# A change to a kernel

A Trainium2 kernel in Tile for eight cores. Each change is traced through the code before it is run; then its result is given, and at the end why.

## The inputs

From the reference program:

~~~python
D_MODEL = 1024
BATCH = 1
SEQ = 256
DEPTH = 2
CHUNK = 64
N_A_LAYERS = DEPTH // 2
N_B_LAYERS = DEPTH - N_A_LAYERS
HEAD_DIM = 64
SB_HEADS = D_MODEL // HEAD_DIM
SB_BLOCK = 128
SW_Q_HEADS = D_MODEL // HEAD_DIM
SW_KV_HEADS = max(1, SW_Q_HEADS // 8)
SW_WINDOW = 128
SW_WINDOW_CHUNKS = SW_WINDOW // CHUNK
ROPE_THETA = 10000.0
N_GROUPS = 4
EXPERTS_PER_GROUP = 8
TOP_K_IN_GROUP = 2
EXPERT_FF = D_MODEL // 2
RMS_EPS = 1e-6
NEG_INF = -1e30
kernel_name = "yoco_stickbreak_swa_sink_hmoe"
_drawn_inputs = setup_float32
def setup_float32(seed: int = 0) -> dict:
    key = jax.random.key(0)
    ks = jax.random.split(key, 20)
    f32 = jnp.float32
    D, NA, NB, L = D_MODEL, N_A_LAYERS, N_B_LAYERS, DEPTH
    G, Eg, F = N_GROUPS, EXPERTS_PER_GROUP, EXPERT_FF
    def nrm(k, shape, scale):
        return jax.random.normal(k, shape, f32) * scale
    def gain(k, shape):
        return 1.0 + 0.02 * jax.random.normal(k, shape, f32)
    sb_w = SB_HEADS * HEAD_DIM
    q_w = SW_Q_HEADS * HEAD_DIM
    kv_w = 2 * SW_KV_HEADS * HEAD_DIM
    return {
        "x": jax.random.normal(ks[0], (BATCH, SEQ, D), f32),
        "a_norm": gain(ks[1], (NA, D)),
        "a_w_qkv": nrm(ks[2], (NA, D, 3 * sb_w), D ** -0.5),
        "a_w_o": nrm(ks[3], (NA, sb_w, D), sb_w ** -0.5),
        "kv_norm": gain(ks[4], (D,)),
        "kv_w": nrm(ks[5], (D, kv_w), D ** -0.5),
        "b_norm": gain(ks[6], (NB, D)),
        "b_w_q": nrm(ks[7], (NB, D, q_w), D ** -0.5),
        "b_sinks": nrm(ks[8], (NB, SW_Q_HEADS), 0.5),
        "b_w_o": nrm(ks[9], (NB, q_w, D), q_w ** -0.5),
        "ffn_norm": gain(ks[10], (L, D)),
        "moe_w_group": nrm(ks[11], (L, D, G), D ** -0.5),
        "moe_b_group": nrm(ks[12], (L, G), 0.01),
        "moe_w_router": nrm(ks[13], (L, D, G, Eg), D ** -0.5),
        "moe_b_router": nrm(ks[14], (L, G, Eg), 0.01),
        "moe_w_gate": nrm(ks[15], (L, G, Eg, D, F), D ** -0.5),
        "moe_w_up": nrm(ks[16], (L, G, Eg, D, F), D ** -0.5),
        "moe_w_down": nrm(ks[17], (L, G, Eg, F, D), F ** -0.5),
        "final_norm": gain(ks[18], (D,)),
    }
def setup_float32(seed=0):
    import zlib
    import numpy as np
    out = dict(_drawn_inputs(seed))
    spreads = {}
    factors = {'kv_norm': 3.284,
     'b_norm': 7.267,
     'b_sinks': 8.0,
     'moe_b_router': 3.561,
     'final_norm': 2.909}
    for name, (base, spread) in spreads.items():
        noise = np.random.default_rng([zlib.crc32(name.encode()), seed]).standard_normal(out[name].shape)
        drawn = base * np.exp(spread * noise) if base else spread * noise
        out[name] = __import__('jax').numpy.asarray(drawn.astype(out[name].dtype))
    for name, factor in factors.items():
        out[name] = (out[name] * factor).astype(out[name].dtype)
    return out
def setup_inputs():
    return {k: jnp.asarray(v).astype(jnp.bfloat16) for k, v in setup_float32(0).items()}
~~~

## The kernel

This version passes the check below.

~~~python
import numpy as np
import ml_dtypes
from concourse import mybir
import concourse.bass as bass
BF = mybir.dt.bfloat16
F32 = mybir.dt.float32
FR = mybir.dt.float32r
ALU = mybir.AluOpType
ACT = mybir.ActivationFunctionType
AX = mybir.AxisListType
A8 = ("core_a", "core_b", "hbm")
NEG = -1.0e30
EPS = 1e-6
def input_shard_spec():
    return {
        "a_w_o": (None, A8, None),
        "b_w_o": (None, A8, None),
        "moe_w_gate": (None, None, A8, None, None),
        "moe_w_up": (None, None, A8, None, None),
        "moe_w_down": (None, None, A8, None, None),
    }
def _constants():
    p = np.arange(128)
    f = {}
    inv = 10000.0 ** (-np.arange(32, dtype=np.float64) / 32.0)
    ang = np.arange(256)[None, :] * inv[p % 32][:, None]
    f["cos"] = np.cos(ang)
    f["sin"] = np.sin(ang)
    fo, cols = {}, []
    o = 0
    for k, v in f.items():
        fo[k] = (o, v.shape[1])
        o += v.shape[1]
        cols.append(np.asarray(v, np.float32))
    fm = np.ascontiguousarray(np.concatenate(cols, 1), np.float32)
    b = {}
    b["ident"] = np.eye(128)
    b["g4"] = ((p[:, None] % 32) == (p[None, :] % 32)) / 1024.0
    b["iota1"] = np.broadcast_to(np.arange(1, 33)[None, :], (128, 32))
    b["ntri"] = -(p[:, None] >= p[None, :]).astype(np.float32)
    b["nones"] = -np.ones((128, 128))
    b["mask"] = np.where(p[:, None] < p[None, :], 0.0, NEG)
    tri = np.zeros((128, 128))
    for t in range(32):
        tri[t, :] = (t < (p % 32)).astype(np.float32)
    b["tri32"] = tri
    on = np.zeros((128, 128))
    on[:32] = 1.0
    b["ones32"] = on
    sel = np.zeros((128, 128))
    for j in range(4):
        sel[j, 32 * j:32 * j + 32] = 1.0
    b["sel4"] = sel
    selh = np.zeros((128, 128))
    selh[0, :64] = 1.0
    selh[1, 64:] = 1.0
    b["selh"] = selh
    bo, cols = {}, []
    o = 0
    for k, v in b.items():
        bo[k] = (o, v.shape[1])
        o += v.shape[1]
        cols.append(np.asarray(v, np.float32))
    bm = np.ascontiguousarray(np.concatenate(cols, 1).astype(ml_dtypes.bfloat16))
    return fm, fo, bm, bo
NW = 14
ENG = (mybir.EngineType.PE, mybir.EngineType.Activation, mybir.EngineType.DVE, mybir.EngineType.Pool, mybir.EngineType.SP)
TAGS = {}
for _tag, _names in {
    "t_xt": "xt P0 wrp P1", "t_vpad": "vpad xgT0 qbd xgT1",
    "t_dg": "dg hh0 dg1 hh1", "t_rB": "rB hT0 hsT hT1", "t_ez0": "ez0 sg0 sg1", "t_ez1": "ez1 ye0 rt1q ye1",
    "t_spl0": "spl0 pw0 rt2q pw1", "t_spl1": "spl1 rB1", "t_wT0": "wT0 xnT0 rt1k xnT1",
    "t_wT1": "wT1 jk", "t_qT": "qT rt2k", "t_kT": "kT kr", "t_wo": "wo0 wo1", "t_oh": "oh xb0 p1 xb1",
    "t_ol": "ol pwT0 pn pwT1 fo", "t_junk": "junk kvh",
}.items():
    for _n in _names.split():
        TAGS[_n] = _tag
def kernel(tc, ins, outs):
    nc = tc.nc
    V, S, G, T = nc.vector, nc.scalar, nc.gpsimd, nc.tensor
    fm, fo, bm, bo = _constants()
    fdram = nc.inline_tensor(fm, name="kc_f32")
    bdram = nc.inline_tensor(bm, name="kc_bf16")
    ds = bass.ds
    x = ins["x"]
    wqkv = ins["a_w_qkv"]
    pid_p = nc.gpsimd.partition_id()
    pid_s = nc.sync.partition_id()
    pid_v = nc.vector.partition_id()
    pid_a = nc.scalar.partition_id()
    import contextlib
    with contextlib.ExitStack() as st:
        cp = st.enter_context(tc.sbuf_pool(name="const", bufs=1))
        wp = st.enter_context(tc.sbuf_pool(name="wts", bufs=1))
        act_pool = st.enter_context(tc.sbuf_pool(name="act", bufs=1))
        xp = st.enter_context(tc.sbuf_pool(name="exch", bufs=1))
        pp = st.enter_context(tc.psum_pool(name="ps", bufs=1))
        class sp:
            @staticmethod
            def tile(shape, dt, name):
                return act_pool.tile(shape, dt, name=name, tag=TAGS.get(name, name))
        def psA(shape=(128, 512), dt=F32):
            return pp.tile(list(shape), dt, name="psA", tag="A", bufs=4)
        def psB(shape=(128, 512), dt=F32):
            return pp.tile(list(shape), dt, name="psB", tag="B", bufs=2)
        def psC(shape=(128, 512), dt=F32):
            return pp.tile(list(shape), dt, name="psC", tag="C", bufs=2)
        yr1 = xp.tile([128, 8, 256], FR, name="yr1")
        xa_ = xp.tile([128, 8, 256], BF, name="xa")
        ca = [xp.tile([128, 8, 32], F32, name=f"ca{l}") for l in range(2)]
        yr_ = xp.tile([128, 8, 256], BF, name="yr")
        ys_ = xp.tile([128, 8, 256], BF, name="ys")
        xa, yr, ys, hsa, fin = [xa_] * 2, [yr_] * 3, [ys_] * 3, yr1, xa_
        hsa4 = yr1[:].rearrange("p r c -> p (r c)").rearrange("p (b r c) -> p b r c", b=2, r=8)
        rsa = xp.tile([128, 8, 4], F32, name="rsa")
        shared = [rsa, yr1, xa_, ca[0], ca[1], yr_]
        cc = st.enter_context(tc.collective(
            replica_groups=[list(range(8))], shared_outs=[t[:] for t in shared], sems=14))
        nsem = [0]
        def allgather(dst, src):
            s = cc.sems[nsem[0]]
            nsem[0] += 1
            inc = cc.remote_dma_broadcast_einops(dst, src, remote_sem=s, repeat="R p f -> S p R f")
            cc.wait_inc(s, inc, acquire=[dst])
        def alltoall(dst, src):
            s = cc.sems[nsem[0]]
            nsem[0] += 1
            inc = cc.remote_dma_broadcast_einops(dst, src, remote_sem=s, rearrange="R p S f -> S p R f")
            cc.wait_inc(s, inc, acquire=[dst])
        st.enter_context(tc.manual_schedule())
        S.preload_act_table_set("natural_log_exp_and_others")
        xt = sp.tile([128, 2, 1024], BF, name="xt")
        xv = x[0].rearrange("(a p) f -> p a f", p=128)
        nc.sync.dma_start(out=xt[:, 0, :], in_=xv[:, 0, :])
        nc.sync.dma_start(out=xt[:, 1, :], in_=xv[:, 1, :])
        cb = cp.tile([128, bm.shape[1]], BF, name="cb")
        nc.scalar.dma_start(out=cb[:, 0:128], in_=bdram[:, 0:128])
        g24 = cp.tile([24, 128], BF, name="g24")
        nc.scalar.dma_start(out=g24[0:8, :], in_=ins["a_norm"][0].rearrange("(k c) -> k c", k=8))
        wb = wp.tile([128, 3, 8, 128], BF, name="wb", tag="w", bufs=NW)
        for i in range(3):
            nc.sync.dma_start(out=wb[:, i],
                              in_=wqkv[0][:, ds(pid_s * 128 + i * 1024, 128)].rearrange("(k p) c -> p k c", p=128))
        nc.sync.dma_start(out=cb[:, 128:], in_=bdram[:, 128:])
        def CF(k):
            o, n = fo[k]
            return cf[:, o:o + n]
        def CB(k):
            o, n = bo[k]
            return cb[:, o:o + n]
        w_qk = wp.tile([128, 2, 8, 128], FR, name="w_qk", tag="w", bufs=NW)
        w_v = wp.tile([128, 8, 128], FR, name="w_v", tag="w", bufs=NW)
        xT = wp.tile([128, 8, 256], FR, name="xT", tag="w", bufs=NW)
        wo0 = sp.tile([128, 1024], BF, name="wo0")
        nc.sync.dma_start(out=wo0[:], in_=ins["a_w_o"][0])
        g12 = cp.tile([4, 3, 256], BF, name="g12")
        bias = cp.tile([1, 2, 36], BF, name="bias")
        wrg = cp.tile([128, 2, 4, 8], BF, name="wrg")
        wrr = cp.tile([128, 2, 4, 64], BF, name="wrr")
        sink2 = cp.tile([2, 1], BF, name="sink2")
        xr = cp.tile([128, 256], BF, name="xr")
        for j in range(4):
            nc.sync.dma_start(out=xr[32 * j:32 * j + 32, :], in_=x[0][ds(pid_s * 32, 32), 256 * j:256 * j + 256])
        small = []
        def sm(out, in_):
            small.append(lambda: nc.sync.dma_start(out=out, in_=in_))
        for l in range(2):
            sm(wrg[:, l], ins["moe_w_group"][l].rearrange("(j p b) c -> p j (b c)", b=2, p=128))
            sm(wrr[:, l], ins["moe_w_router"][l].rearrange("(j p b) g e -> p j (b g e)", b=2, p=128))
            if l == 0:
                sm(g12[:, 0:2, :], ins["ffn_norm"][:, :].rearrange("l (j c) -> j l c", j=4))
                sm(bias[:, :, 0:4], ins["moe_b_group"][:, :].unsqueeze(0))
                sm(bias[:, :, 4:36], ins["moe_b_router"][:].rearrange("l g e -> l (g e)").unsqueeze(0))
        sm(g24[8:16, :], ins["b_norm"][0].rearrange("(k c) -> k c", k=8))
        sm(g24[16:24, :], ins["kv_norm"][:].rearrange("(k c) -> k c", k=8))
        sm(g12[:, 2, :], ins["final_norm"][:].rearrange("(j c) -> j c", j=4))
        sm(sink2[:], ins["b_sinks"][0][ds(pid_s * 2, 2)].unsqueeze(1))
        hist = []
        DEPTH = 4
        SYNC = mybir.DependencyInfo(mybir.DependencyClass.Sync, mybir.DependencyReason.DATA)
        def wdma(out, in_, after=()):
            i = nc.sync.dma_start(out=out, in_=in_)
            ii = getattr(i, "ins", i)
            if len(hist) >= DEPTH:
                tc.add_manual_dep(ii, hist[-DEPTH].name, SYNC, reason="pace")
            for d in after:
                tc.add_manual_dep(ii, getattr(d, "ins", d).name, SYNC, reason="gate")
            hist.append(ii)
        wt = {}
        def moe_loads(l):
            units = []
            def unit(key, shape, sl, in_):
                def go(after=()):
                    if key not in wt:
                        wt[key] = wp.tile(shape, BF, name="w%s%d%d" % key, tag="w", bufs=NW)
                    wdma(wt[key][:, sl], in_, after)
                units.append(go)
            for kind, nm in (("g", "moe_w_gate"), ("u", "moe_w_up")):
                for q in range(4):
                    for g in range(4):
                        unit((kind, l, q), [128, 4, 2, 512], g,
                             ins[nm][l][g, 0, 256 * q:256 * q + 256, :].rearrange("(k p) f -> p k f", p=128))
            for q in range(4):
                for g in range(4):
                    unit(("d", l, q), [128, 4, 1024], g, ins["moe_w_down"][l][g, 0, 128 * q:128 * q + 128, :])
            return units
        for i, go in enumerate(moe_loads(0)):
            if i == 44:
                last0 = []
            if i >= 44:
                last0.append(go)
            else:
                go()
                if i >= 2 and small:
                    small.pop(0)()
        epst = cp.tile([128, 2], F32, name="epst")
        G.memset(epst[:, 0:1], EPS)
        G.memset(epst[:, 1:2], 1.0)
        eps_c, one_c = epst[:, 0:1], epst[:, 1:2]
        vpad = sp.tile([128, 2, 2, 128], FR, name="vpad")
        G.memset(vpad[:].rearrange("p a h c -> p (a h c)").bitcast(F32), 0.0)
        ones_r = cp.tile([128, 128], FR, name="ones_r")
        G.memset(ones_r[:].bitcast(F32), 1.0)
        ntri_r = cp.tile([128, 128], FR, name="ntri_r")
        nones_r = cp.tile([128, 128], FR, name="nones_r")
        G.memset(nones_r[:].bitcast(F32), -1.0)
        ident_r = cp.tile([128, 128], FR, name="ident_r")
        ident_f = cp.tile([128, 128], F32, name="ident_f")
        g4_f = cp.tile([128, 128], F32, name="g4_f")
        gps = psC((128, 24), BF)
        T.transpose(out=gps[:, 0:8], in_=g24[0:8, :], identity=CB("ident")[0:8, 0:8])
        gcol = cp.tile([128, 24], F32, name="gcol")
        V.tensor_copy(gcol[:, 0:8], gps[:, 0:8])
        def late_setup():
            G.tensor_copy(w_v[:], wb[:, 2])
            G.tensor_copy(ident_r[:], CB("ident"))
            G.tensor_copy(ident_f[:], CB("ident"))
            G.tensor_copy(g4_f[:], CB("g4"))
        ss0 = sp.tile([128, 2], F32, name="ss0")
        junk = sp.tile([128, 1024], BF, name="junk")
        S.activation(junk[:], xt[:, 0, :], ACT.Square, accum_out=ss0[:, 0:1])
        V.scalar_tensor_tensor(junk[:], xt[:, 1, :], 1.0, xt[:, 1, :], ALU.mult, ALU.mult, accum_out=ss0[:, 1:2])
        ms0 = sp.tile([128, 2], F32, name="ms0")
        S.activation(ms0[:], ss0[:], ACT.Ln, bias=eps_c, scale=1.0 / 1024)
        rstd0 = sp.tile([128, 2], F32, name="rstd0")
        S.activation(rstd0[:], ms0[:], ACT.Exp, scale=-0.5)
        for kk in range(2):
            pt = psC((128, 4, 256), BF)
            for k4 in range(4):
                k = kk * 4 + k4
                for a in range(2):
                    T.transpose(out=pt[:, k4, 128 * a:128 * a + 128], in_=xt[:, a, 128 * k:128 * k + 128],
                                identity=CB("ident"))
            for k4 in range(4):
                k = kk * 4 + k4
                if k4 % 2 == 0:
                    V.tensor_scalar(xT[:, k, :], pt[:, k4, :], gcol[:, k:k + 1], None, ALU.mult)
                else:
                    S.mul(xT[:, k, :], pt[:, k4, :], gcol[:, k:k + 1])
        V.tensor_copy(w_qk[:, 0], wb[:, 0])
        S.copy(w_qk[:, 1], wb[:, 1])
        late_setup()
        qps = psA()
        for k in range(8):
            T.matmul(qps[:, 0:256], w_qk[:, 0, k, :], xT[:, k, :], start=(k == 0), stop=(k == 7))
        dg = sp.tile([128, 2, 128], FR, name="dg")
        for a in range(2):
            V.tensor_scalar(dg[:, a, :], CB("ident"), rstd0[:, a:a + 1], None, ALU.mult)
        rbp = psB()
        T.matmul(rbp[:, 0:256], ones_r[:], dg[:].rearrange("p a c -> p (a c)"), start=True, stop=True)
        rB = sp.tile([128, 256], F32, name="rB")
        S.copy(rB[:], rbp[:, 0:256])
        qT = sp.tile([128, 256], FR, name="qT")
        V.scalar_tensor_tensor(qT[:], qps[:, 0:256], 0.125, rB[:], ALU.mult, ALU.mult)
        kps = psA()
        for k in range(8):
            T.matmul(kps[:, 0:256], w_qk[:, 1, k, :], xT[:, k, :], start=(k == 0), stop=(k == 7))
        kT = sp.tile([128, 256], FR, name="kT")
        V.tensor_mul(kT[:], kps[:, 0:256], rB[:])
        V.tensor_copy(ntri_r[:], CB("ntri"))
        zp = []
        for h in range(2):
            z = psB()
            hs = slice(64 * h, 64 * h + 64)
            T.matmul(z[:, 0:256], kT[hs, 0:128], qT[hs, :], start=True, stop=False, skip_group_check=True)
            T.matmul(z[:, 256:384], kT[hs, 128:256], qT[hs, 128:256], start=False, stop=False, skip_group_check=True)
            T.matmul(z[:, 0:128], CB("ident"), CB("mask"), start=False, stop=False, skip_group_check=True)
            T.matmul(z[:, 256:384], CB("ident"), CB("mask"), start=False, stop=True, skip_group_check=True)
            zp.append(z)
        vps = psA()
        for a in range(2):
            for k in range(8):
                T.matmul(vps[:, 128 * a:128 * a + 128], xT[:, k, 128 * a:128 * a + 128], w_v[:, k, :],
                         start=(k == 0), stop=(k == 7))
        lzs, spls, wTs = [], [], []
        for h in range(2):
            lz = sp.tile([128, 384], F32, name=f"ez{h}")
            V.tensor_scalar(lz[:], zp[h][:, 0:384], 40.0, None, ALU.min)
            S.activation(lz[:], lz[:], ACT.Exp)
            S.activation(lz[:], lz[:], ACT.Ln, bias=one_c)
            lzs.append(lz)
        for h in range(2):
            z = zp[h]
            spl = sp.tile([128, 384], FR, name=f"spl{h}")
            V.tensor_tensor(spl[:], z[:, 0:384], lzs[h][:], ALU.max)
            T.matmul(z[:, 0:256], ntri_r[:], spl[:, 0:256], start=False, stop=False, skip_group_check=True)
            T.matmul(z[:, 128:256], nones_r[:], spl[:, 256:384], start=False, stop=False, skip_group_check=True)
            T.matmul(z[:, 256:384], ntri_r[:], spl[:, 256:384], start=False, stop=True, skip_group_check=True)
        for a in range(2):
            for h in range(2):
                o_ = vpad[:, a, h, 64 * h:64 * h + 64]
                i_ = vps[:, 128 * a + 64 * h:128 * a + 64 * h + 64]
                if a == 0:
                    S.mul(o_, i_, rstd0[:, a:a + 1])
                else:
                    V.tensor_scalar(o_, i_, rstd0[:, a:a + 1], None, ALU.mult)
        for h in range(2):
            wT = sp.tile([128, 384], FR, name=f"wT{h}")
            S.activation(wT[:], zp[h][:, 0:384], ACT.Exp)
            wTs.append(wT)
        ops = psC()
        for h in range(2):
            T.matmul(ops[:, 0:256], vpad[:, 0, h, :], wTs[h][:, 0:256], start=(h == 0), stop=False,
                     skip_group_check=True)
            T.matmul(ops[:, 128:256], vpad[:, 1, h, :], wTs[h][:, 256:384], start=False, stop=(h == 1),
                     skip_group_check=True)
        oh = sp.tile([128, 256], BF, name="oh")
        S.copy(oh[:], ops[:, 0:256])
        ol = sp.tile([128, 256], BF, name="ol")
        V.tensor_sub(ol[:], ops[:, 0:256], oh[:])
        def out_proj(srcs, wo, dst):
            ev = []
            for sp2 in range(4):
                yp = psA((128, 2, 256))
                for s2 in range(2):
                    s_ = 2 * sp2 + s2
                    for n, src in enumerate(srcs):
                        for j in range(4):
                            T.matmul(yp[32 * j:32 * j + 32, s2, :], src[:, 32 * s_:32 * s_ + 32],
                                     wo[:, 256 * j:256 * j + 256], start=(n == 0), stop=(n == len(srcs) - 1),
                                     tile_position=(0, 32 * j))
                if sp2 % 2 == 0:
                    ev.append(V.tensor_copy(dst[:, 2 * sp2:2 * sp2 + 2, :], yp[:]))
                else:
                    ev.append(S.copy(dst[:, 2 * sp2:2 * sp2 + 2, :], yp[:]))
            return ev[2:]
        ys1 = wp.tile([128, 8, 256], FR, name="ys1", tag="w", bufs=NW)
        out_proj([oh, ol], wo0, ys1)
        for go in last0:
            go()
        l1 = moe_loads(1)
        def emit(n, after=()):
            for k in range(min(n, len(l1))):
                l1.pop(0)(after if k == 0 else ())
        cf = cp.tile([128, fm.shape[1]], F32, name="cf")
        wqb = sp.tile([128, 8, 128], BF, name="wqb")
        kvb = wp.tile([128, 8, 256], BF, name="kvb", tag="w", bufs=NW)
        wcat = sp.tile([128, 8, 576], FR, name="wcat")
        wdma(wqb[:], ins["b_w_q"][0][:, ds(pid_s * 128, 128)].rearrange("(k p) c -> p k c", p=128))
        wdma(kvb[:], ins["kv_w"][:, :].rearrange("(k p) c -> p k c", p=128))
        wdma(cf[:], fdram[:, :])
        wo1 = sp.tile([128, 1024], BF, name="wo1")
        wdma(wo1[:], ins["b_w_o"][0])
        alltoall(yr1[:], ys1[:])
        gain4 = cp.tile([128, 3, 256], BF, name="gain4")
        gp2 = psB()
        T.matmul(gp2[:], CB("sel4")[0:4, :], g12[:, 0:2, :], start=True, stop=True)
        S.copy(gain4[:, 0:2, :].rearrange("p a c -> p (a c)"), gp2[:])
        gp3 = psB()
        T.matmul(gp3[:, 0:256], CB("sel4")[0:4, :], g12[:, 2, :], start=True, stop=True)
        S.copy(gain4[:, 2, :], gp3[:, 0:256])
        skp = psB()
        T.matmul(skp[:, 0:1], CB("selh")[0:2, :], sink2[:], start=True, stop=True)
        skc = cp.tile([128, 2], F32, name="skc")
        S.copy(skc[:, 0:1], skp[:, 0:1])
        S.mul(skc[:, 1:2], skp[:, 0:1], 8.0)
        gps2 = psC((128, 24), BF)
        T.transpose(out=gps2[:], in_=g24[:], identity=CB("ident")[0:24, 0:24])
        V.tensor_copy(gcol[:, 8:24], gps2[:, 8:24])
        gf = cp.tile([128, 2, 4, 2], F32, name="gf")
        gfp = psC((128, 2, 2, 4), BF)
        for l in range(2):
            for b in range(2):
                T.transpose(out=gfp[:, l, b, :], in_=g12[:, l, b::2], identity=CB("ident")[0:4, 0:4])
        V.tensor_copy(gf[:].rearrange("p l j b -> p l b j"), gfp[:])
        wr = cp.tile([128, 2, 4, 2, 36], F32, name="wr")
        biasB = cp.tile([128, 2, 36], F32, name="biasB")
        bp = psB()
        T.matmul(bp[:, 0:72], CB("ones32")[0:1, :], bias[:].rearrange("o l c -> o (l c)"), start=True, stop=True)
        S.copy(biasB[:].rearrange("p l c -> p (l c)"), bp[:, 0:72])
        for l in range(2):
            for c0, n, src in ((0, 4, wrg), (4, 32, wrr)):
                G.tensor_tensor(wr[:, l].rearrange("p j b c -> p (j b) c")[:, :, c0:c0 + n],
                                src[:, l].rearrange("p j (b c) -> p (j b) c", b=2),
                                gf[:, l].rearrange("p j b -> p (j b)").unsqueeze(2).to_broadcast([128, 8, n]), ALU.mult)
        hp = psC()
        T.matmul(hp[:, 0:256], CB("ident"), xr[:], start=True, stop=False, skip_group_check=True)
        for r in range(8):
            T.matmul(hp[:, 0:256], ident_r[:], yr1[:, r, :], start=False, stop=(r == 7), skip_group_check=True)
        def sumsq(hp, nm):
            ssq = sp.tile([128, 1], F32, name=f"ssq{nm}")
            jk = sp.tile([128, 256], F32, name="jk")
            S.activation(jk[:], hp[:, 0:256], ACT.Square, accum_out=ssq[:])
            return ssq
        def rstd(ssq, nm, n=1):
            mp = psB()
            T.matmul(mp[:, 0:1], g4_f[:], ssq[:], start=True, stop=True)
            lnv = sp.tile([128, 1], F32, name=f"lnv{nm}")
            S.activation(lnv[:], mp[:, 0:1], ACT.Ln, bias=eps_c)
            rs = sp.tile([128, n], F32, name=f"rs{nm}")
            S.activation(rs[:], lnv[:].to_broadcast([128, n]), ACT.Exp, scale=-0.5)
            return rs
        def split_hl(h):
            hi = sp.tile([128, 256], BF, name="res_hi")
            S.copy(hi[:], h[:])
            lo = sp.tile([128, 256], BF, name="res_lo")
            V.tensor_sub(lo[:], h[:], hi[:])
            return hi, lo
        def reduce_add(yrt, hl):
            hp = psC()
            for n, t in enumerate(hl):
                T.matmul(hp[:, 0:256], CB("ident"), t[:], start=(n == 0), stop=False)
            for r in range(8):
                T.matmul(hp[:, 0:256], CB("ident"), yrt[:, r, :], start=False, stop=(r == 7))
            return hp
        def route(l, hp):
            ssq = sumsq(hp, f"r{l}")
            h = sp.tile([128, 256], F32, name=f"hr{l}")
            V.tensor_copy(h[:], hp[:, 0:256])
            tp = psC((128, 2, 128))
            T.transpose(out=tp[:, 0, :], in_=h[:, 0::2], identity=ident_f[:])
            rs = rstd(ssq, f"r{l}")
            T.transpose(out=tp[:, 1, :], in_=h[:, 1::2], identity=ident_f[:])
            hT = sp.tile([128, 2, 128], F32, name=f"xnT{l}")
            V.tensor_copy(hT[:], tp[:])
            xb = sp.tile([128, 256], BF, name=f"xb{l}")
            xbi = V.scalar_tensor_tensor(xb[:], h[:], rs[:], gain4[:, l, :], ALU.mult, ALU.mult)
            allgather(xa[l][:], xb[:])
            if l == 1:
                emit(2, [xbi])
            lp = psB()
            for j in range(4):
                for b in range(2):
                    for jj in range(4):
                        T.matmul(lp[32 * jj:32 * jj + 32, 0:36], hT[:, b, 32 * j:32 * j + 32],
                                 wr[:, l, j, b, :], start=(j == 0 and b == 0), stop=(j == 3 and b == 1),
                                 tile_position=(0, 32 * jj), skip_group_check=True)
            L = sp.tile([128, 36], F32, name=f"L{l}")
            V.scalar_tensor_tensor(L[:], lp[:, 0:36], rs[:], biasB[:, l, :], ALU.mult, ALU.add)
            ngm = sp.tile([128, 1], F32, name=f"ngm{l}")
            V.tensor_reduce(ngm[:], L[:, 0:4], AX.X, ALU.max, negate=True)
            eg = sp.tile([128, 4], F32, name=f"eg{l}")
            gs = sp.tile([128, 1], F32, name=f"gs{l}")
            S.activation(eg[:], L[:, 0:4], ACT.Exp, bias=ngm[:], accum_out=gs[:])
            rcg = sp.tile([128, 1], F32, name=f"rcg{l}")
            pen = sp.tile([128, 4], F32, name=f"pen{l}")
            V.tensor_scalar(pen[:], L[:, 0:4], ngm[:], 0.0, ALU.add, ALU.is_lt)
            lm = sp.tile([128, 4, 8], F32, name=f"lm{l}")
            V.scalar_tensor_tensor(lm[:], pen[:].unsqueeze(2).to_broadcast([128, 4, 8]), NEG,
                                   L[:, 4:36].rearrange("p (g e) -> p g e", e=8), ALU.mult, ALU.add)
            lmf = lm[:].rearrange("p g e -> p (g e)")
            m8 = sp.tile([128, 8], F32, name=f"m8{l}")
            V.max(m8[:], lmf)
            nl1 = sp.tile([128, 1], F32, name=f"nl1{l}")
            V.tensor_scalar(nl1[:], m8[:, 0:1], -1.0, None, ALU.mult)
            ee = sp.tile([128, 32], F32, name=f"ee{l}")
            S.activation(ee[:], lmf, ACT.Exp, bias=nl1[:])
            V.reciprocal(rcg[:], gs[:])
            em = sp.tile([128, 32], F32, name=f"em{l}")
            es = sp.tile([128, 1], F32, name=f"es{l}")
            V.scalar_tensor_tensor(em[:], lmf, m8[:, 1:2], ee[:], ALU.is_ge, ALU.mult, accum_out=es[:])
            cwb = sp.tile([128, 32], F32, name=f"cwb{l}")
            rce = sp.tile([128, 1], F32, name=f"rce{l}")
            V.reciprocal(rce[:], es[:])
            cwi = V.tensor_scalar(cwb[:], em[:], rce[:], rcg[:], ALU.mult, ALU.mult)
            hl = split_hl(h)
            S.preload_act_table(ACT.Silu)
            allgather(ca[l][:], cwb[:])
            if l == 1:
                emit(48, [cwi])
            return hl
        def moe(l, dst):
            cav = ca[l][:].rearrange("p r (g e) -> p r g e", e=8)
            cw = sp.tile([128, 8, 4], F32, name=f"cw{l}")
            V.tensor_copy(cw[:].unsqueeze(3), cav[:, :, :, ds(pid_v, 1)])
            mk = sp.tile([128, 8, 4], BF, name=f"mk{l}")
            V.tensor_scalar(mk[:], cw[:], 0.0, None, ALU.is_gt)
            pps = psC()
            T.matmul(pps[:, 0:32], CB("tri32"), mk[:].rearrange("p r e -> p (r e)"), start=True, stop=False,
                     skip_group_check=True)
            for r in range(7):
                n = 7 - r
                T.matmul(pps[:, 4 * (r + 1):32], CB("ones32"), mk[:, r:r + 1, :].to_broadcast([128, n, 4]),
                         start=False, stop=(r == 6), skip_group_check=True)
            pm = sp.tile([128, 32], BF, name=f"pm{l}")
            V.scalar_tensor_tensor(pm[:], pps[:, 0:32], 1.0, mk[:].rearrange("p r e -> p (r e)"), ALU.add, ALU.mult)
            P = sp.tile([128, 8, 128], BF, name=f"P{l}")
            Pe = P[:].rearrange("p r (e c) -> p (r e) c", c=32)
            pmx = sp.tile([128, 1], F32, name=f"pmx{l}")
            xgT = sp.tile([128, 8, 128], BF, name=f"xgT{l}")
            pw = sp.tile([32, 8, 128], BF, name=f"pw{l}")
            pwT = sp.tile([128, 8, 32], BF, name=f"pwT{l}")
            sg = sp.tile([128, 512], F32, name=f"sg{l}")
            hh = sp.tile([128, 512], BF, name=f"hh{l}")
            hT = sp.tile([128, 4, 128], BF, name=f"hT{l}")
            ye = sp.tile([128, 1024], BF, name=f"ye{l}")
            bigf = sp.tile([1, 1], F32, name=f"bigf{l}")
            big = sp.tile([1, 1], mybir.dt.int32, name=f"big{l}")
            regs = []
            def rnd(extra):
                for q in range(2):
                    V.tensor_tensor(Pe[:, 16 * q:16 * q + 16],
                                    pm[:, 16 * q:16 * q + 16].unsqueeze(2).to_broadcast([128, 16, 32]),
                                    CB("iota1").unsqueeze(1).to_broadcast([128, 16, 32]), ALU.is_equal)
                xg = [psA((128, 2, 128)) for _ in range(4)]
                for r in range(8):
                    for b in range(2):
                        for j in range(4):
                            q = slice(32 * j, 32 * j + 32)
                            T.matmul(xg[j][:, b, :], xa[l][q, r, 128 * b:128 * b + 128], P[q, r, :],
                                     start=(r == 0 and b == 0), stop=(r == 7), tile_position=(32 * j, 0),
                                     skip_group_check=True)
                if not extra:
                    V.tensor_reduce(pmx[:], pm[:], AX.X, ALU.max)
                    mxp = psC()
                    T.transpose(out=mxp[0:1, 0:128], in_=pmx[:], identity=ident_f[:])
                for j in range(4):
                    if j % 2 == 0:
                        V.tensor_copy(xgT[:, 2 * j:2 * j + 2, :], xg[j][:])
                    else:
                        S.copy(xgT[:, 2 * j:2 * j + 2, :], xg[j][:])
                if not extra:
                    V.tensor_reduce(bigf[:], mxp[0:1, 0:128], AX.X, ALU.max)
                    V.tensor_scalar(big[:], bigf[:], 15.5, 1.0 / 32, ALU.add, ALU.mult)
                gp_, up_ = psB(), psB()
                def ffn_in(kind, dstp, c0, c1):
                    for k in range(8):
                        t = wt[(kind, l, k // 2)]
                        for e in range(4):
                            T.matmul(dstp[32 * e:32 * e + 32, c0:c1], xgT[:, k, 32 * e:32 * e + 32],
                                     t[:, e, k % 2, c0:c1], start=(k == 0 and c0 == 0), stop=(k == 7),
                                     tile_position=(0, 32 * e), skip_group_check=True)
                eng = V if extra else G
                eng.tensor_tensor(pw[:].rearrange("p r (e c) -> p (r e) c", c=32), Pe[0:32],
                                  cw[0:32].rearrange("p r e -> p (r e)").unsqueeze(2).to_broadcast([32, 32, 32]),
                                  ALU.mult)
                ffn_in("g", gp_, 0, 512)
                S.activation(sg[:, 0:256], gp_[:, 0:256], ACT.Silu)
                S.activation(sg[:, 256:512], gp_[:, 256:512], ACT.Silu)
                pwp = psC((128, 8, 32), BF)
                for r in range(8):
                    T.transpose(out=pwp[:, r, :], in_=pw[:, r, :], identity=CB("ident")[0:32, 0:32])
                V.tensor_copy(pwT[:], pwp[:])
                htp = psC((128, 4, 128), BF)
                for q in range(2):
                    c = slice(256 * q, 256 * q + 256)
                    ffn_in("u", up_, 256 * q, 256 * q + 256)
                    V.tensor_mul(hh[:, c], sg[:, c], up_[:, c])
                for q in range(2):
                    for f in (2 * q, 2 * q + 1):
                        T.transpose(out=htp[:, f, :], in_=hh[:, 128 * f:128 * f + 128], identity=CB("ident"))
                    V.tensor_copy(hT[:, 2 * q:2 * q + 2, :], htp[:, 2 * q:2 * q + 2, :])
                if not extra:
                    regs.append(nc.values_load(big[:], engines=ENG, min_val=0, max_val=8))
                yps = [psB(), psB()]
                for f in range(4):
                    t = wt[("d", l, f)]
                    for q in range(2):
                        for e in range(4):
                            T.matmul(yps[q][32 * e:32 * e + 32, :], hT[:, f, 32 * e:32 * e + 32],
                                     t[:, e, 512 * q:512 * q + 512], start=(f == 0), stop=(f == 3),
                                     tile_position=(0, 32 * e))
                V.tensor_copy(ye[:, 0:512], yps[0][:])
                S.copy(ye[:, 512:1024], yps[1][:])
                ev = []
                for sp2 in range(4):
                    yp = psA((128, 2, 256))
                    for s2 in range(2):
                        for j in range(4):
                            T.matmul(yp[32 * j:32 * j + 32, s2, :], pwT[:, 2 * sp2 + s2, :],
                                     ye[:, 256 * j:256 * j + 256], start=True, stop=True, tile_position=(0, 32 * j))
                    d = dst[:, 2 * sp2:2 * sp2 + 2, :]
                    if extra:
                        V.tensor_add(d, yp[:], d)
                    elif sp2 % 2 == 0:
                        ev.append(V.tensor_copy(d, yp[:]))
                    else:
                        ev.append(S.copy(d, yp[:]))
                return ev[2:]
            ev = rnd(False)
            with tc.If(regs[0] > 1):
                with tc.For_i(1, regs[0], 1, hint_engines=list(ENG)) as _:
                    V.tensor_scalar(pm[:], pm[:], 32.0, None, ALU.subtract)
                    rnd(True)
            S.preload_act_table_set("natural_log_exp_and_others")
            return ev
        hl0 = route(0, hp)
        e3 = moe(0, ys[0])
        alltoall(yr[0][:], ys[0][:])
        emit(7, e3)
        wq_r, wq2, wk_r, wk2, vw_r = (wcat[:, :, a:b] for a, b in
                                      ((0, 128), (128, 256), (256, 384), (384, 512), (512, 576)))
        gk = gcol[:, 16:24].unsqueeze(2).to_broadcast([128, 8, 64])
        kvh = sp.tile([128, 8, 2, 64], BF, name="kvh")
        V.tensor_tensor(wq_r, wqb[:], gcol[:, 8:16].unsqueeze(2).to_broadcast([128, 8, 128]), ALU.mult)
        G.tensor_copy(kvh[:], kvb[:].rearrange("p k (s c) -> p k s c", s=2)[:, :, :, ds((pid_p // 4) * 64, 64)])
        V.tensor_tensor(wk_r[:, :, 0:64], kvh[:, :, 0, :], gk, ALU.mult)
        G.tensor_tensor(vw_r, kvh[:, :, 1, :], gk, ALU.mult)
        def halves(t, n):
            v = t.rearrange("p k (h s i) -> p k h s i", s=2, i=32)
            return v[:, :, 0:n, 0, :], v[:, :, 0:n, 1, :]
        (qa, qb), (qa2, qb2) = halves(wq_r, 2), halves(wq2, 2)
        for h in range(2):
            S.mul(qa2[:, :, h], qb[:, :, h], -1.0)
            S.copy(qb2[:, :, h], qa[:, :, h])
        G.tensor_copy(wk_r[:, :, 64:128], wk_r[:, :, 0:64])
        S.mul(wk2[:, :, 0:32], wk_r[:, :, 32:64], -1.0)
        S.copy(wk2[:, :, 32:64], wk_r[:, :, 0:32])
        G.tensor_copy(wk2[:, :, 64:128], wk2[:, :, 0:64])
        qbd = sp.tile([128, 4, 2, 64], FR, name="qbd")
        G.memset(qbd[:].rearrange("p a h c -> p (a h c)").bitcast(F32), 0.0)
        hp = reduce_add(yr[0], hl0)
        ssq = sumsq(hp, "a1")
        h1 = sp.tile([128, 256], F32, name="h1")
        V.tensor_copy(h1[:], hp[:, 0:256])
        tp = psC((128, 2, 128))
        T.transpose(out=tp[:, 0, :], in_=h1[:, 0:128], identity=ident_f[:])
        rs1 = rstd(ssq, "a1", 4)
        T.transpose(out=tp[:, 1, :], in_=h1[:, 128:256], identity=ident_f[:])
        hsT = sp.tile([128, 2, 128], FR, name="hsT")
        V.tensor_copy(hsT[:, 0, :], tp[:, 0, :])
        allgather(hsa4[:, 0], hsT[:, 0, :])
        allgather(rsa[:], rs1[:])
        e4 = V.tensor_copy(hsT[:, 1, :], tp[:, 1, :])
        allgather(hsa4[:, 1], hsT[:, 1, :])
        emit(18, [e4])
        hl1 = split_hl(h1)
        def hblk(k):
            j, b = k % 4, k // 4
            return hsa4[:, b, :, 32 * j:32 * j + 32]
        def kmap(k):
            return 2 * (k % 4) + k // 4
        dg1 = sp.tile([32, 8, 32], FR, name="dg1")
        V.tensor_tensor(dg1[:], ident_f[0:32, 0:32].unsqueeze(1).to_broadcast([32, 8, 32]),
                        rsa[0:32, :, 0:1].to_broadcast([32, 8, 32]), ALU.mult)
        qp, kp, v1p = psA(), psA(), psA()
        rbp = psB()
        def proj(bh):
            for o, c, w_ in ((kp, 0, wk_r), (kp, 256, wk2), (qp, 0, wq_r), (qp, 256, wq2), (v1p, 0, vw_r)):
                m = 64 if o is v1p else 128
                for k in range(4 * bh, 4 * bh + 4):
                    T.matmul(o[0:m, c:c + 256], w_[:, kmap(k), :], hblk(k), start=(k == 0 and c == 0),
                             stop=(k == 7), skip_group_check=True)
        proj(0)
        T.matmul(rbp[:, 0:256], ones_r[0:32, :], dg1[:].rearrange("p r t -> p (r t)"), start=True, stop=True)
        rB1 = sp.tile([128, 256], F32, name="rB1")
        S.copy(rB1[:], rbp[:, 0:256])
        V.tensor_mul(CF("cos"), CF("cos"), rB1[:])
        V.tensor_mul(CF("sin"), CF("sin"), rB1[:])
        proj(1)
        def rope(pt, nm):
            t1 = sp.tile([128, 256], F32, name=f"rt1{nm}")
            V.tensor_mul(t1[:], pt[:, 0:256], CF("cos"))
            t2 = sp.tile([128, 256], F32, name=f"rt2{nm}")
            V.tensor_mul(t2[:], pt[:, 256:512], CF("sin"))
            return t1, t2
        t1, t2 = rope(kp, "k")
        kr = sp.tile([128, 256], FR, name="kr")
        G.tensor_add(kr[:], t1[:], t2[:])
        t1, t2 = rope(qp, "q")
        for h in range(2):
            hs = slice(64 * h, 64 * h + 64)
            (V if h == 0 else G).tensor_add(qbd[hs, :, h, :], t1[hs, :].rearrange("p (c q) -> p c q", c=4),
                                            t2[hs, :].rearrange("p (c q) -> p c q", c=4))
        vT = sp.tile([64, 256], BF, name="vT")
        V.tensor_mul(vT[:], v1p[0:64, 0:256], rB1[0:64, :])
        WIN = [0, 0, 64, 128]
        sps = psB((128, 4, 128))
        for c in range(4):
            T.matmul(sps[:, c, :], qbd[:, c].rearrange("p h q -> p (h q)"), kr[:, WIN[c]:WIN[c] + 128],
                     start=True, stop=True)
        vtp = psC((128, 3, 64), BF)
        for wi, w0 in enumerate((0, 64, 128)):
            T.transpose(out=vtp[:, wi, :], in_=vT[:, w0:w0 + 128], identity=CB("ident")[0:64, 0:64])
        v1 = sp.tile([128, 3, 64], BF, name="v1")
        S.copy(v1[:], vtp[:])
        V.memset(sps[:, 0, 64:128], NEG)
        mx = sp.tile([128, 4], F32, name="mx")
        ngm = sp.tile([128, 4], F32, name="ngm1")
        p1 = sp.tile([128, 4, 128], BF, name="p1")
        rsum = sp.tile([128, 4], F32, name="rsum")
        esk = sp.tile([128, 4], F32, name="esk")
        den = sp.tile([128, 4], F32, name="den")
        rden = sp.tile([128, 4], F32, name="rden")
        pn = sp.tile([128, 4, 128], BF, name="pn")
        pTp = psC((128, 4, 128), BF)
        pT = sp.tile([128, 4, 128], BF, name="pT")
        for g in range(2):
            c2 = slice(2 * g, 2 * g + 2)
            V.tensor_reduce(mx[:, c2], sps[:, c2, :], AX.X, ALU.max)
            V.tensor_scalar(ngm[:, c2], mx[:, c2], skc[:, 1:2], -0.125, ALU.max, ALU.mult)
            for c in (2 * g, 2 * g + 1):
                S.activation(p1[:, c, :], sps[:, c, :], ACT.Exp, bias=ngm[:, c:c + 1], scale=0.125,
                             accum_out=rsum[:, c:c + 1])
                if c == 0:
                    continue
                if c % 2 == 1:
                    S.activation(esk[:, c2], ngm[:, c2], ACT.Exp, bias=skc[:, 0:1])
        for g in range(2):
            c2 = slice(2 * g, 2 * g + 2)
            V.tensor_add(den[:, c2], rsum[:, c2], esk[:, c2])
            V.reciprocal(rden[:, c2], den[:, c2])
            for c in (2 * g, 2 * g + 1):
                V.tensor_scalar(pn[:, c, :], p1[:, c, :], rden[:, c:c + 1], None, ALU.mult)
                T.transpose(out=pTp[:, c, :], in_=pn[:, c, :], identity=CB("ident"))
            (V.tensor_copy if g == 0 else S.copy)(pT[:, c2, :], pTp[:, c2, :])
        o1p = psC()
        for c in range(4):
            for h in range(2):
                T.matmul(o1p[64 * h:64 * h + 64, 64 * c:64 * c + 64], v1[:, WIN[c] // 64, :],
                         pT[:, c, 64 * h:64 * h + 64], start=True, stop=True, tile_position=(0, 64 * h))
        oT1 = sp.tile([128, 256], BF, name="oT1")
        S.copy(oT1[:], o1p[:, 0:256])
        e5 = out_proj([oT1], wo1, ys[1])
        alltoall(yr[1][:], ys[1][:])
        emit(7, e5)
        hp = reduce_add(yr[1], hl1)
        hl2 = route(1, hp)
        moe(1, ys[2])
        alltoall(yr[2][:], ys[2][:])
        hp = reduce_add(yr[2], hl2)
        rs2 = rstd(sumsq(hp, "f"), "f")
        fo_ = sp.tile([128, 256], BF, name="fo")
        V.scalar_tensor_tensor(fo_[:], hp[:, 0:256], rs2[:], gain4[:, 2, :], ALU.mult, ALU.mult)
        allgather(fin[:], fo_[:])
        ov = outs[0][0].rearrange("(r t) (j c) -> j t r c", r=8, j=4)
        for j in range(4):
            e = nc.sync if j % 2 == 0 else nc.scalar
            e.dma_start(out=ov[j], in_=fin[32 * j:32 * j + 32, :, :])
~~~

## The check

Each version is built for the chip and then run in the instruction-level simulator with its race detector on. The run must end, and the outputs must be finite and agree with the reference within bounds. A version can fail by a data race, a semaphore race, a deadlock, NaN or inf, wrong values, a read of memory that it has not written, or a refusal by the build. The simulator fills memory that was never written with NaN and refuses most reads of bytes that still belong to an earlier tile. Tile gives a tile its slot at its first write; tiles of one tag take their slots in the order in which the code first writes them, while other ready work may be reordered; a deadlock over slots is found when the kernel is built. The race detector takes semaphore waits and drains, with what follows from them, as order. Queue order serves between TensorE's matmuls and transposes, except in the row-tile case below; on another engine it does not order a compute instruction's write after an earlier compute instruction's read, whatever the distance. It also counts as data races, when nothing orders them, two engines on one PSUM bank and 32-partition quadrant, reads included; two matmuls from different row tiles of one tiling mode into one bank and quadrant; and two Pool instructions in which different Q7 cores both read or both write the same 16 partitions, the cores being counted from each operand's start partition. A wait on an engine's compute instruction covers its earlier compute instructions. Most reads of SBUF or PSUM bytes last written under another tensor's name are refused, padding included.

## Change 1, to the kernel above

~~~diff
--- before.py
+++ after.py
@@ -416,12 +416,18 @@
             lo = sp.tile([128, 256], BF, name="res_lo")
             V.tensor_sub(lo[:], h[:], hi[:])
             return hi, lo
-        def reduce_add(yrt, hl):
+        def fill(n):
+            ft = psA()
+            for _ in range(n):
+                T.matmul(ft[:], CB("ident"), cb[:, 0:512], start=True, stop=True)
+        def residual(hl):
             hp = psC()
             for n, t in enumerate(hl):
-                T.matmul(hp[:, 0:256], CB("ident"), t[:], start=(n == 0), stop=False)
+                T.matmul(hp[:, 0:256], CB("ident"), t[:], start=(n == 0), stop=False, skip_group_check=True)
+            return hp
+        def reduce_add(yrt, hp):
             for r in range(8):
-                T.matmul(hp[:, 0:256], CB("ident"), yrt[:, r, :], start=False, stop=(r == 7))
+                T.matmul(hp[:, 0:256], CB("ident"), yrt[:, r, :], start=False, stop=(r == 7), skip_group_check=True)
             return hp
         def route(l, hp):
             ssq = sumsq(hp, f"r{l}")
@@ -474,12 +480,13 @@
             V.reciprocal(rce[:], es[:])
             cwi = V.tensor_scalar(cwb[:], em[:], rce[:], rcg[:], ALU.mult, ALU.mult)
             hl = split_hl(h)
+            fill(8)
             S.preload_act_table(ACT.Silu)
             allgather(ca[l][:], cwb[:])
             if l == 1:
                 emit(48, [cwi])
             return hl
-        def moe(l, dst):
+        def moe(l, dst, hl):
             cav = ca[l][:].rearrange("p r (g e) -> p r g e", e=8)
             cw = sp.tile([128, 8, 4], F32, name=f"cw{l}")
             V.tensor_copy(cw[:].unsqueeze(3), cav[:, :, :, ds(pid_v, 1)])
@@ -547,11 +554,12 @@
                 ffn_in("g", gp_, 0, 512)
                 S.activation(sg[:, 0:256], gp_[:, 0:256], ACT.Silu)
                 S.activation(sg[:, 256:512], gp_[:, 256:512], ACT.Silu)
-                pwp = psC((128, 8, 32), BF)
+                tpp = psC((128, 768), BF)
+                pwp = tpp[:, 0:256].rearrange("p (r t) -> p r t", t=32)
+                htp = tpp[:, 256:768].rearrange("p (f c) -> p f c", c=128)
                 for r in range(8):
                     T.transpose(out=pwp[:, r, :], in_=pw[:, r, :], identity=CB("ident")[0:32, 0:32])
-                V.tensor_copy(pwT[:], pwp[:])
-                htp = psC((128, 4, 128), BF)
+                V.tensor_copy(pwT[:], pwp)
                 for q in range(2):
                     c = slice(256 * q, 256 * q + 256)
                     ffn_in("u", up_, 256 * q, 256 * q + 256)
@@ -588,14 +596,15 @@
                         ev.append(S.copy(d, yp[:]))
                 return ev[2:]
             ev = rnd(False)
+            hp = residual(hl)
             with tc.If(regs[0] > 1):
                 with tc.For_i(1, regs[0], 1, hint_engines=list(ENG)) as _:
                     V.tensor_scalar(pm[:], pm[:], 32.0, None, ALU.subtract)
                     rnd(True)
             S.preload_act_table_set("natural_log_exp_and_others")
-            return ev
+            return ev, hp
         hl0 = route(0, hp)
-        e3 = moe(0, ys[0])
+        e3, hp = moe(0, ys[0], hl0)
         alltoall(yr[0][:], ys[0][:])
         emit(7, e3)
         wq_r, wq2, wk_r, wk2, vw_r = (wcat[:, :, a:b] for a, b in
@@ -619,7 +628,7 @@
         G.tensor_copy(wk2[:, :, 64:128], wk2[:, :, 0:64])
         qbd = sp.tile([128, 4, 2, 64], FR, name="qbd")
         G.memset(qbd[:].rearrange("p a h c -> p (a h c)").bitcast(F32), 0.0)
-        hp = reduce_add(yr[0], hl0)
+        hp = reduce_add(yr[0], hp)
         ssq = sumsq(hp, "a1")
         h1 = sp.tile([128, 256], F32, name="h1")
         V.tensor_copy(h1[:], hp[:, 0:256])
@@ -651,6 +660,7 @@
                 for k in range(4 * bh, 4 * bh + 4):
                     T.matmul(o[0:m, c:c + 256], w_[:, kmap(k), :], hblk(k), start=(k == 0 and c == 0),
                              stop=(k == 7), skip_group_check=True)
+        fill(7)
         proj(0)
         T.matmul(rbp[:, 0:256], ones_r[0:32, :], dg1[:].rearrange("p r t -> p (r t)"), start=True, stop=True)
         rB1 = sp.tile([128, 256], F32, name="rB1")
@@ -724,11 +734,13 @@
         e5 = out_proj([oT1], wo1, ys[1])
         alltoall(yr[1][:], ys[1][:])
         emit(7, e5)
-        hp = reduce_add(yr[1], hl1)
+        hp = residual(hl1)
+        fill(5)
+        hp = reduce_add(yr[1], hp)
         hl2 = route(1, hp)
-        moe(1, ys[2])
+        _, hp = moe(1, ys[2], hl2)
         alltoall(yr[2][:], ys[2][:])
-        hp = reduce_add(yr[2], hl2)
+        hp = reduce_add(yr[2], hp)
         rs2 = rstd(sumsq(hp, "f"), "f")
         fo_ = sp.tile([128, 256], BF, name="fo")
         V.scalar_tensor_tensor(fo_[:], hp[:, 0:256], rs2[:], gain4[:, 2, :], ALU.mult, ALU.mult)
~~~

### Trace

1. Hunks in diff order.
- `fill(n)` is new: one tag-A PSUM tile, n full-bank matmuls reading `cb[:, 0:512]`.
- `reduce_add` is split. `residual(hl)` allocates the tag-C tile and issues the two identity matmuls; `reduce_add(yrt, hp)` adds the eight received rows. Both gain `skip_group_check=True`.
- `route` gets `fill(8)` after `split_hl`.
- `moe` takes `hl`. `pwp` and `htp` become two views of one tag-C tile `tpp`, (128, 768) bf16.
- `residual(hl)` goes between `rnd(False)` and the `If`, and `moe` returns `ev, hp`.
- The layer-0 callers are adapted; `fill(7)` precedes `proj(0)`.
- In the layer-1 attention tail: `residual(hl1)`, `fill(5)`, `reduce_add`. The last moe is adapted too.
- No semaphore of the collective and no SBUF tag changes.

2. Shapes in `fill`. `cb` holds ident 128, g4 128, iota1 32, ntri 128, nones 128 and more, so columns 0:512 exist. They are written by the two loads `cb[:, 0:128]` and `cb[:, 128:]`. The output is 512 fp32 = 2048 B, one bank. Both operands are bf16 in SBUF with K=128. Each matmul has start and stop set, so each overwrites the last; nothing accumulates and nothing reads `ft`. Repeated PE writes to one bank from the same full-array position are covered by queue order. Legal.

3. Tag A slots (four) around the fills. Can a fill hold a slot that another tile needs while waiting on it?
- `fill(8)` in `route(0)` follows the four `yp` of `out_proj`, each evacuated by VectorE or ScalarE. Its slot frees after a copy that does not depend on the fill. The four `xg` tiles come next; the one sharing the fill's slot needs only the fill to finish.
- `fill(7)` is traced after `qp, kp, v1p = psA(), psA(), psA()`, but a slot is taken at first write. The first writes run ft, kp, qp, v1p: four tiles in four slots, whose earlier holders are moe `yp` tiles that get evacuated. `proj(1)` reuses the same three.
- `fill(5)` comes after the second `out_proj`; `fill(8)` of `route(1)` follows it. Neither waits for a later tile.
No cycle forms on tag A.

4. Row tiles. `xg[j]` is written with `tile_position=(32 * j, 0)`, while `ft` came from the full array in a possibly shared bank. Queue order is not to be relied on across row tiles, so is there another order? The chain is: `fill(8)` on PE, then `pps` matmuls on PE, then VectorE's `pm` from `pps`, then `Pe` from `pm`, then `xg` matmuls reading `P`. VectorE's wait on `pps` covers the earlier fill, and `xg` waits on VectorE. In addition, a full-array matmul and a 32-row tile are not two row tiles of one tiling mode. The `P` dependency closes it. `fill(7)` and `fill(5)` are followed in their slots by K=128 work first.

5. Packing `tpp`. 768 bf16 = 1536 B, inside a 2 KiB bank. `tpp[:, 0:256]` splits into r=8, t=32; `tpp[:, 256:768]` into f=4, c=128. `htp` starts at byte 512 and each transpose output is an even, unit-step run starting on a 4-byte boundary, so no half-word is lost. The Trainium skill says a 2-byte transpose clears `has_written` bits over its bank, not data, and always overwrites. Nothing accumulates in this bank, so `pwp` data survives and `htp` needs no bits.

6. Could VectorE read `pwp` while PE writes `htp` in the same bank? The order is `V.tensor_copy(pwT[:], pwp)`, then `V.tensor_mul(hh[:, c], ...)` for q=0 and q=1, then transposes reading `hh`. The first `htp` transpose must wait for the VectorE product that made `hh[:, 0:256]`, which is later on VectorE than the `pwT` copy. A wait covers earlier instructions of that engine, so the copy is done. The second pair of transposes against the first `hT` copy is the same tensor and bank on two engines, which Tile serialises by bank. The `pwp` transposes have K=32 at row 0, those of `htp` K=128: different tiling modes, and that VectorE wait lies between them.

7. Tag C slots (two) through moe. Layer 0 by first write: `pps`, `mxp`, `tpp`, residual `hp`.
- `pps` takes a slot and is read into `pm`.
- `mxp` takes the other and is read by the `bigf` reduce.
- `tpp` follows `pps` and is read by `pwT` and `hT` copies.
- `hp` follows `mxp`, already read; its first matmul waits for that.
`hp` then stays live through the loop. The body `rnd(True)` skips `mxp` and allocates only `tpp`: one slot needed, and the first `tpp` has been drained. With the old separate `pwp` and `htp` two would be live together; the packing removes that. First, middle and last trips use the same bank, never that of `hp`.

8. After the loop: `reduce_add(yr[0], hp)` finishes the held tile. Then `tp` takes the slot of `tpp`, free by then. In layer 1, `o1p` is evacuated to `oT1` before `out_proj`, and `residual(hl1)` takes a slot; no tag-C tile lies between it and its `reduce_add`. `route(1)` uses `hp` and `tp` as before. The final moe repeats step 7. No deadlock found.

9. Accumulation over the pause. `residual` issues start=True on `hi`, then start=False on `lo`, over columns 0:256. That clears and then sets the bank's bits. The loop's matmuls go to tags A, B and the other C bank, so no `first_mm` reaches this bank. The later rows r=0..7 with start=False add. The sum equals the old one, in the same order: hi, lo, eight rows.

10. Lifetime of `res_hi` and `res_lo`, one slot each. `residual(hl0)` reads them in `moe(0)`, before `split_hl(h1)` writes the next pair; the reads moved earlier, which shortens lifetimes. `hl1` is read before `split_hl` in `route(1)`, and `hl2` inside `moe(1)`. Each is written under its own name before the read.

11. Python names: both `moe` calls pass three arguments and unpack two values; `emit(7, e3)` still gets the list of instructions. `htp[:, f, :]` indexes a three-dimensional view. These hold.

12. Forecast: nothing found fails. The riskiest access is the `hp` bank held open across the dynamic loop, closed by `tpp = psC((128, 768), BF)`, which leaves the loop needing a single tag-C slot. The remaining doubt is how the builder treats a tile live across the `If`. The version should pass.

Verdict before the run: it passes the check (chance of passing: 87 in 100).

### Result

The version passed the check.

## Why change 1 passed

A near version deadlocked:

~~~text
concourse.bass_interp.DeadlockException: Deadlock detected!
Tile psC_1040 (needed by I-915, BassTileConditionalBlock from kernel.py::599) is waiting for a slot of tag 'C' of pool 'ps' (bufs=2); only 1 of that tag's slots is held (by psC_912), but this control-flow block can't start until as many are free as its body uses.
If the tiles on a line above must be live at the same time, raise bufs= for their tag or give some of them another tag.
Core 0, ins I-1199, InstLoadActFuncSet from kernel.py::603 deadlocked waiting for instruction I-915, BassTileConditionalBlock from kernel.py::599 to start in instruction I-1199
[cut]
~~~

From that version to this one:

~~~diff
--- before.py
+++ after.py
@@ -555,9 +555,10 @@
                 S.activation(sg[:, 0:256], gp_[:, 0:256], ACT.Silu)
                 S.activation(sg[:, 256:512], gp_[:, 256:512], ACT.Silu)
-                pwp = psC((128, 8, 32), BF)
+                tpp = psC((128, 768), BF)
+                pwp = tpp[:, 0:256].rearrange("p (r t) -> p r t", t=32)
+                htp = tpp[:, 256:768].rearrange("p (f c) -> p f c", c=128)
                 for r in range(8):
                     T.transpose(out=pwp[:, r, :], in_=pw[:, r, :], identity=CB("ident")[0:32, 0:32])
-                V.tensor_copy(pwT[:], pwp[:])
-                htp = psC((128, 4, 128), BF)
+                V.tensor_copy(pwT[:], pwp)
                 for q in range(2):
                     c = slice(256 * q, 256 * q + 256)
~~~

The place most likely to break is the tag-C PSUM pool, which has two slots. `hp = residual(hl)` now stands before `with tc.If(regs[0] > 1):`, and the tile's last accumulation and readers come in and after `reduce_add`, past the block. One slot is therefore held for the block's whole length.

The deciding rule comes from the message: a control-flow block cannot start until as many slots of a tag are free as its body uses for tiles first written in it. In the near version the body, `rnd(True)`, created `pwp` and `htp`. `mxp` is skipped by `if not extra:`, so the count was two. With one slot held by psC_912, only one could be free. `reduce_add` comes after the block, so the holder could not be released. The message does not say which line made psC_912, but by the code every other tag-C tile written before the block has its last reader before it, so the holder is the residual tile.

`tpp = psC((128, 768), BF)` makes both transposes views of one tile of 1536 B, inside a 2 KiB bank, so the body uses one slot.

Sharing the bank is sound. The `htp` transposes read `hh`, written by VectorE after its `pwT` copy. By the Trainium skill's account of PSUM, a 2-byte transpose clears bits over its bank but not data. The residual sits in the other bank, so its bits survive.

On a chip. No chip run of this version is shown, and a pass in the simulator leaves that open.

The trace in hindsight. Step 7 decided it: one tag-C tile in the body.

Step 7 is wrong that "two would be live together". By step 6's own chain, `pwp` is read into `pwT` before the first `htp` write. The message shows the block wants its body's slots free before it starts.

Step 4's "fill(5) are followed in their slots by K=128 work first" is false under rotation over four slots: `fill(8)`, then two `xg` tiles, then the third `xg`, K=32, takes that slot. Slot choice is not printed. The `pps`, `pm`, `P` chain still orders it.

Step 12's doubt about a tile live across the `If` is settled: the build accepts it.

To carry over. When a change keeps a pool tile live across a Tile `If` or loop, count the slots of its tag that the tiles first written in the body use and check that this many remain free beside the held tile, even where the body's tiles are not live together.
